# A change to a kernel

A Trainium2 kernel in raw Bass. Each change is traced through the code before it is run; then its result is given, and at the end why.

## The inputs

From the reference program:

~~~python
D_MODEL = 1024
BATCH = 1
SEQ = 512
DEPTH = 2
N_BRANCHES = 4
BRANCH_WIDTH = D_MODEL // 4
HEAD_DIM = 64
N_HEADS = BRANCH_WIDTH // HEAD_DIM
HGRN_CHUNK = 64
IDX_HEADS = 8
IDX_DIM = 32
TOPK_MAX = 256
Q_BLOCK = 128
ROPE_THETA = 10000.0
RWKV_W_LORA = 32
RWKV_A_LORA = 32
RWKV_V_LORA = 32
RWKV_G_LORA = 64
RWKV_COLS = 3 * BRANCH_WIDTH + RWKV_W_LORA + RWKV_A_LORA + RWKV_G_LORA
D_FF = 4 * D_MODEL
NORM_EPS = 1e-6
RWKV_GN_EPS = 64e-5
MASK_VALUE = -1e30
COL_SIZES = (
    BRANCH_WIDTH, BRANCH_WIDTH, BRANCH_WIDTH, BRANCH_WIDTH,
    BRANCH_WIDTH, BRANCH_WIDTH, BRANCH_WIDTH,
    IDX_HEADS * IDX_DIM, IDX_DIM, IDX_HEADS,
    RWKV_COLS,
    BRANCH_WIDTH, BRANCH_WIDTH, BRANCH_WIDTH, N_HEADS,
    N_BRANCHES * D_MODEL,
)
IN_COLS = sum(COL_SIZES)
kernel_name = 'hybrid_gated_hgrn2_dsa_rwkv7_fox'
F32 = jnp.float32
_drawn_inputs = setup_inputs
def setup_inputs(seed: int = 0) -> dict:
    key = jax.random.key(seed)
    ks = jax.random.split(key, 32)
    W = BRANCH_WIDTH
    def nrm(k, shape, scale):
        return scale * jax.random.normal(k, shape, F32)
    def gain(k, n):
        return 1.0 + nrm(k, (DEPTH, n), 0.02)
    return {
        'x': nrm(ks[0], (BATCH, SEQ, D_MODEL), 1.0),
        'norm_mix_pre': gain(ks[1], D_MODEL),
        'norm_mix_post': gain(ks[2], D_MODEL),
        'norm_mlp_pre': gain(ks[3], D_MODEL),
        'norm_mlp_post': gain(ks[4], D_MODEL),
        'w_in': nrm(ks[5], (DEPTH, D_MODEL, IN_COLS), D_MODEL ** -0.5),
        'w_branch': nrm(ks[6], (DEPTH, N_BRANCHES, W, D_MODEL), W ** -0.5),
        'w_out': nrm(ks[7], (DEPTH, D_MODEL, D_MODEL), D_MODEL ** -0.5),
        'hgrn_lb_logits': nrm(ks[8], (DEPTH, W), 1.0),
        'hgrn_norm_w': gain(ks[9], HEAD_DIM),
        'fox_f_bias': 2.0 + nrm(ks[10], (DEPTH, N_HEADS), 0.5),
        'rwkv_mu': jax.random.uniform(ks[11], (DEPTH, RWKV_COLS), F32),
        'rwkv_w0': -3.0 + nrm(ks[12], (DEPTH, W), 1.0),
        'rwkv_w2': nrm(ks[13], (DEPTH, RWKV_W_LORA, W), 0.5 * RWKV_W_LORA ** -0.5),
        'rwkv_a0': nrm(ks[14], (DEPTH, W), 0.5),
        'rwkv_a2': nrm(ks[15], (DEPTH, RWKV_A_LORA, W), RWKV_A_LORA ** -0.5),
        'rwkv_g2': nrm(ks[16], (DEPTH, RWKV_G_LORA, W), RWKV_G_LORA ** -0.5),
        'rwkv_k_k': 0.85 + nrm(ks[17], (DEPTH, W), 0.05),
        'rwkv_k_a': 1.0 + nrm(ks[18], (DEPTH, W), 0.05),
        'rwkv_r_k': nrm(ks[19], (DEPTH, N_HEADS, HEAD_DIM), 0.1),
        'rwkv_ln_w': gain(ks[20], W),
        'rwkv_ln_b': nrm(ks[21], (DEPTH, W), 0.02),
        'rwkv_v0': nrm(ks[22], (DEPTH - 1, W), 0.5),
        'rwkv_v1': nrm(ks[23], (DEPTH - 1, W, RWKV_V_LORA), W ** -0.5),
        'rwkv_v2': nrm(ks[24], (DEPTH - 1, RWKV_V_LORA, W), RWKV_V_LORA ** -0.5),
        'w_up': nrm(ks[25], (DEPTH, D_MODEL, D_FF), D_MODEL ** -0.5),
        'w_down': nrm(ks[26], (DEPTH, D_FF, D_MODEL), D_FF ** -0.5),
    }
def setup_inputs(seed=0):
    import zlib
    import numpy as np
    out = dict(_drawn_inputs(seed))
    spreads = {}
    factors = {'norm_mlp_pre': 2.72,
     'norm_mlp_post': 2.907,
     'hgrn_norm_w': 13.517,
     'rwkv_ln_w': 19.107,
     'rwkv_ln_b': 18.539,
     'norm_mix_post': 2.749,
     'fox_f_bias': 5.521,
     'rwkv_r_k': 4.058}
    for name, (base, spread) in spreads.items():
        noise = np.random.default_rng([zlib.crc32(name.encode()), seed]).standard_normal(out[name].shape)
        drawn = base * np.exp(spread * noise) if base else spread * noise
        out[name] = jnp.asarray(drawn.astype(out[name].dtype))
    for name, factor in factors.items():
        out[name] = (out[name] * factor).astype(out[name].dtype)
    return out
~~~

## The kernel

This version passes the check below. Parts that the changes do not touch are left out, as marked.

~~~python
import numpy as np
import concourse.bass as bass
from concourse import mybir
from contextlib import ExitStack
LAYERS, T, D = 2, 512, 1024
P = 128
KT = D // P
W = D // 4
HD = 64
H = W // HD
NT = T // P
FT = W // P
IH, IDIM, TOPK = 8, 32, min(256, T // 4)
# ... lines 14 to 17 left out
CH = KT * P
CHM = CH + FT * P
SLOTS, AHEAD = 4, 3
A_Q, A_F, A_I, A_G = 0, 256, 512, 768
B_Q, B_K, B_V, B_IQ, B_IK, B_IW = 1024, 1280, 1536, 1792, 2048, 2080
C_R, C_K, C_V, C_L = 2088, 2344, 2600, 2856
D_Q, D_K, D_V, D_F, GATE = 2984, 3240, 3496, 3752, 3756
SM_IK, SM_F, SM_IW = 0, 32, 64
PROJ_A = (("af", "fm", 2), ("aq", "fm", 2), ("ag", "fm", 2), ("ai", "tm", 2))
PROJ_B = (("bs", "fm", 1), ("bq", "fm", 2), ("bk", "fm", 2), ("biq", "fm", 2), ("bv", "tm", 2))
# ... lines 28 to 42 stand in the diff
TAKEN_BY = {e: [sum(x[3] == e for x in DENSE[:k + 1]) for k in range(MLP0)] for e in ("act", "dve")}
ACT0, DVE0 = TAKEN_BY["act"][-1], TAKEN_BY["dve"][-1]
UNITS = MLP0 + 16 * QUARTERS
CHUNK_OF, FIRST_OF = [], []
for k, (name, i, kind, _) in enumerate(DENSE):
    if kind == "br" and i % 4:
        CHUNK_OF.append(CHUNK_OF[-1])
# ... lines 50 to 55 left out
CHUNKS = MLP_CHUNK0 + 16 * QUARTERS
# ... lines 57 to 65 left out
END, _n = [], 0
for _, _, kind, _ in DENSE:
    _n += FT if kind == "br" else KT
    END.append(_n)
def schedule():
    reach, taken, gated = {}, {}, {}
    at = 0
    def place(key, steps, limit):
        nonlocal at
        at = max(at, min(at + steps, END[INDEX[limit]]))
        reach[key], taken[key], gated[key] = at, at - TAKE_LAG, at - GATE_LAG
    def all_of(key, last):
        nonlocal at
        end = END[INDEX[last]]
        at = max(at, end)
        reach[key], taken[key], gated[key] = at, max(end, at - TAKE_LAG), max(end, at - GATE_LAG)
    all_of("A0", ("aq", 1))
    all_of("A", ("ag", 1))
    for lv in range(8):
# ... lines 85 to 87 left out
    for c in range(NT):
        place(("a_chunk", c), FILL["a_chunk"], ("cl", 0))
    for i in range(2):
        place(("a_norm", i), FILL["a_norm"], ("cl", 0))
    all_of("B", ("bv", 1))
    for r in range(7):
        place(("b_rope", r), FILL["b_rope"], ("branch0", KT - 1))
    for i in range(3 * IH):
# ... lines 96 to 129 stand in the diff
                ("foxb", 1), ("mu", 7), ("w0", 2), ("a0", 2), ("kk", 2), ("ka", 2), ("rk", 2), ("lnw", 2),
                ("lnb", 2), ("v0", 2), ("flag", 1)):
    PC[name] = _n
    _n += n
NPAR = _n
PAR = NPAR + 256 + 64 + 256
CC, _n = {}, 0
for name, n in (("ones", P), ("eps", 1), ("ident", P), ("blk", P), ("roth", P), ("roti", P), ("rep", P), ("reprot", P),
                ("cneg", P), ("slt", P), ("sle", P), ("sgt", P), ("sel", H), ("seg", T)):
    CC[name] = _n
    _n += n
NCON = _n
NHEAD = P + 1
LEVELS = [2 ** i for i in range(7)]
# ... lines 144 to 181 left out
        self.handle, self.name, self.per_layer, self.count = handle, name, per_layer, 0
    def at(self, layer, k):
        return self.handle, layer * self.per_layer + k
    def up(self, times=1):
        self.count += times
        return self.handle, 1
def trunk_kernel(nc, x_in, wproj, wmerge, wrest, par_in, con_in, mask_in, rope_in, out):
# ... lines 189 to 191 left out
    MUL, ADD, SUB = ALU.mult, ALU.add, ALU.subtract
    ctx = ExitStack()
    with ctx:
        def sb(name, shape, dt=f32):
            return ctx.enter_context(nc.sbuf_tensor(name, shape, dt))
# ... lines 197 to 203 left out
        whi = sb("w_hi", [P, SLOTS, CH], f32r)
        wlo0 = nc.sbuf_base
        wraw = sb("w_raw", [P, SLOTS, CH])
        assert nc.sbuf_base == wlo0 + SLOTS * CH * 4
        wlo = nc.alloc_sbuf_tensor_at("w_lo", [P, SLOTS, CH], f32r, offset=wlo0)
        wsp = [whi, wlo]
        slab0 = nc.sbuf_base
        slab = sb("slab", [P, 20, FT * T])
# ... lines 212 to 217 left out
        con = sb("con", [P, NCON])
        msk = sb("msk", [P, 2 * len(LEVELS) * P], u8)
        par = sb("par", [P, PAR])
# ... lines 221 to 224 left out
        st = sb("st", [P, FT, HD])
        lb = sb("lb", [P, 2, FT])
        col = sb("col", [P, 8, 8])
# ... lines 228 to 231 left out
        def S(i, half=None):
            v = slab[:, i, :].rearrange("p (t n) -> p t n", t=FT)
            return v if half is None else v[:, half, :]
        def C(name, lo=0, hi=P, n=P):
            return con[lo:hi, CC[name]:CC[name] + n]
        def pcol(name, i=0, lo=0, hi=P):
            return par[lo:hi, PC[name] + i:PC[name] + i + 1]
# ... lines 239 to 262 left out
        once = ctx.enter_context(nc.semaphore("tables_loaded"))
        ones_loaded = ctx.enter_context(nc.semaphore("ones_loaded"))
        par_first = ctx.enter_context(nc.semaphore("params_first_loaded"))
# ... lines 266 to 268 left out
        cleared = ctx.enter_context(nc.semaphore("buffers_cleared"))
# ... lines 270 to 272 left out
        w_arrived = [ctx.enter_context(nc.semaphore(f"weights_arrived_{s}")) for s in range(SLOTS)]
# ... lines 274 to 276 left out
        w_hi_done = signal("weights_hi_ready", CHUNKS)
        w_split = signal("weights_split", CHUNKS)
# ... lines 279 to 297 left out
        a_prep = signal("a_gate_logit_ready", 1)
        a_ln = signal("a_log_gate_ready", 1)
        a_sig = signal("a_sigmoids_ready", 4)
        a_diff = signal("a_decay_exponents_ready", 8)
        a_exp = signal("a_decays_ready", 9)
        a_ops = signal("a_level_operands_ready", 9)
# ... lines 304 to 310 left out
        a_st = signal("a_state_ready", NT + 1)
# ... lines 312 to 317 left out
        lb_exp = signal("bound_exps_ready", 1)
# ... lines 319 to 321 left out
        b_rope = signal("b_rope_done", 7)
        b_ix = signal("b_index_scores_ready", IH * 3)
# ... lines 324 to 387 left out
        def _(sp):
            def load(c, src):
                sp.dma_start(wraw[:, SLOT[c], :], src[:, :, 0:CH].rearrange("a p n -> (a p) n")).then_inc(w_arrived[SLOT[c]], 16)
            def load_branch(c, src):
                sp.dma_start(wraw[:, SLOT[c], :].rearrange("p (a n) -> p a n", a=4), src[:, :, CH:CHM].rearrange("a p n -> p a n"))                    .then_inc(w_arrived[SLOT[c]], 16)
            def load_x(i):
                sp.dma_start(x[:, 2 * i:2 * i + 2, :].rearrange("p k t -> p (k t)"), x_in[:, 2 * i * T:(2 * i + 2) * T])\
# ... lines 395 to 407 stand in the diff
                    return src[bass.ds(sp.snap(layer * per_layer + at), n)]
                for c in range(SLOTS, MLP_CHUNK0):
                    name, i, kind, _ = DENSE[FIRST_OF[c]]
                    sp.wait_ge(*dense_done.at(layer, FREED_BY[BEFORE[c]] + 1))
                    if kind == "br":
                        load_branch(c, rows(wmerge, 4 * KT, int(name[-1]) * KT + i, 4))
                    elif name.startswith("gate"):
# ... lines 415 to 419 left out
                with sp.Fori(0, QUARTERS) as q:
                    for j in range(16):
                        need = sp.snap(layer * UNITS + q * 16 + (MLP0 + j - SLOTS + 1))
                        sp.wait_ge(dense_done.handle, need)
                        load(MLP_CHUNK0 + j, wrest[bass.ds(sp.snap(layer * NREST + q * 16 + (KT + j)), 1)])
                for c in range(SLOTS):
                    sp.wait_ge(*dense_done.at(layer, UNITS - SLOTS + c + 1))
                    load(CHUNKS + c, rows(wproj, -NPROJ, NPROJ + c))
            for i in range(4):
                sp.wait_ge(x_tiles.handle, KT + LAYERS * 2 * KT - KT + 2 * i + 2)
                sp.dma_start(out[:, 2 * i * T:(2 * i + 2) * T], x[:, 2 * i:2 * i + 2, :].rearrange("p k t -> p (k t)"))\
                    .then_inc(stored, 16)
            sp.wait_ge(stored, 64)
        @block.tensor
        def _(pe):
            pe.wait_ge(ones_loaded, 16)
            pe.wait_ge(cleared, 1)
            mm = pe.matmul
            with pe.Fori(0, LAYERS) as L:
# ... lines 439 to 447 left out
                def begin(d):
                    name, i, kind, _ = DENSE[d]
                    c = CHUNK_OF[d]
                    if kind == "br":
# ... lines 452 to 458 stand in the diff
                    if d >= 4:
                        taker = DENSE[d - 4][3]
                        pe.wait_ge(*{"act": act_took, "dve": dve_took}[taker].at(L, TAKEN_BY[taker][d - 4]))
                def dense(place_):
                    for s_ in range(step[0], REACH[place_]):
                        d = sum(e <= s_ for e in END)
                        name, i, kind, _ = DENSE[d]
# ... lines 466 to 503 left out
                def norm_total(j, b, first):
# ... lines 505 to 507 left out
                    mm(ps[b][:, :], C("ones"), tmp[:, (KT - 1) % 4, :], start=False, stop=True).then_inc(*sumsq.up())
                def attention(which, q, k, v, pt):
                    base = 16 * which
                    def logits(i):
# ... lines 512 to 516 left out
                        last = which == 0
# ... lines 518 to 552 left out
                pe.wait_ge(once, ONCE)
# ... lines 554 to 559 left out
                E, k_ = S(5), S(1)
                for lv in range(8):
                    dense(("a_level", lv))
                    pe.wait_ge(*a_ops.at(L, lv + 1))
                    for b in range(4):
                        lo = (b % 2) * HD
                        if lv:
                            pe.wait_ge(*a_sc_used.at(L, (lv - 1) * NT + b + 1))
# ... lines 568 to 579 left out
                pe.wait_ge(*a_ops.at(L, 9))
# ... lines 581 to 592 left out
                pe.wait_ge(*act_took.at(L, TAKEN_BY["act"][INDEX[("ai", 1)]]))
                for c in range(NT):
                    pe.wait_ge(*a_st.at(L, c + 1))
# ... lines 596 to 692 left out
                tm = [slab[:, i, :].rearrange("p (c n) -> p c n", c=NT) for i in (1, 2, 4)]
                LTm, MTm, RBm, RKm, X_, XT_, R_, *PPs = c_halves
                for c in range(NT):
# ... lines 696 to 712 left out
                    for lv in range(1, 7):
                        if lv > 1:
                            pe.wait_ge(*c_xxu.at(L, 11 * c + 2 * (lv - 1)))
# ... lines 716 to 721 left out
                        pe.wait_ge(*c_ppu.at(L, 6 * c + lv))
# ... lines 723 to 767 left out
                for t in range(FT):
                    mm(ps[4 + t][:, :], C("blk"), S(3, t), start=True, stop=True).then_inc(*c_mean.up())
                dense(("c_norm", 0))
                for t in range(FT):
# ... lines 772 to 774 left out
                    mm(ps[6 + t][:, :], C("blk"), S(5, t), start=True, stop=True).then_inc(*c_var.up())
# ... lines 776 to 789 left out
                pe.wait_ge(*act_took.at(L, TAKEN_BY["act"][INDEX[("dv", 1)]]))
# ... lines 791 to 794 left out
                def quarter(q, times, extra=lambda j: None):
                    def unit(j, k, src):
                        return product3(ps[j % 4][:, :], weights(MLP_CHUNK0 + j, k), [v[:, k, :] for v in src], k == 0, k == KT - 1)
                    def ready(j):
                        pe.wait_ge(*w_split.at(L, q * 16 + (MLP_CHUNK0 + j + 1)))
# ... lines 800 to 816 left out
                def eps_term(j):
                    if j == 10:
                        pe.wait_ge(*xsummed.at(L, KT - 1))
                        mm(ps[4][:, :], C("ones"), xsq[:, 0, :], start=True, stop=True).then_inc(*sumsq.up())
# ... lines 821 to 825 left out
                quarter(QUARTERS - 1, 1, eps_term)
                norm_total(3, 5, False)
        @block.scalar
        def _(act):
            fn = act.activation
# ... lines 831 to 851 stand in the diff
                    fn(whi[:, SLOT[c], :], wraw[:, SLOT[c], :], ACT.Copy).then_inc(*w_hi_done.up(times))
                def copy(o_, scale=1.0):
                    return lambda b_: fn(o_, b_, ACT.Copy, scale=scale)
                def tokens(slab_i, i):
                    return copy(slab[:, slab_i, i * T:(i + 1) * T])
# ... lines 857 to 863 left out
                def forget(i):
                    fn(S(1, i), S(2, i), ACT.Sigmoid, scale=-1.0)
                    fn(S(2, i), S(2, i), ACT.Sigmoid).then_inc(*a_sig.up())
                def out_gate(i):
                    fn(S(19, i), S(3, i), ACT.Sigmoid).then_inc(*a_sig.up())
                to_sbuf = {"ai": lambda i: tokens_rstd(4, i),
# ... lines 870 to 873 left out
                           "dv": lambda i: tokens(12, i)}
                place = [0]
                def gate_free(n, m):
                    g = n * 2 + m // 4 - 1
                    if g >= 0:
                        n_, m_ = g // 2, g % 2 * 4 + m % 4
                        if n_:
# ... lines 881 to 889 stand in the diff
                        c = CHUNK_OF[d]
                        if by == "act":
                            act.wait_ge(*dense_done.at(L, d + 1))
                            b_ = ps[(BANK0 + d) % 4][:, :]
                            if name.startswith("gate"):
                                gate_free(int(name[-1]), i)
                                ins = fn(tmp[:, i % 4, :], b_, ACT.Sigmoid)
                            elif name == "out":
                                if i > 4:
                                    act.wait_ge(*added.at(L, i - 4))
                                fn(tmp[:, i % 4, :] if i else rstd[:, :], b_, ACT.Square).then_inc(*squared.up())
                                ins = fn(mix[:, i, :], b_, ACT.Copy)
                            else:
                                ins = to_sbuf[name](i)(b_)
                            ins.then_inc(*act_took.up())
                        elif name in RAW:
                            act.wait_ge(*dve_took.at(L, TAKEN_BY["dve"][d]))
                            if name == "af":
# ... lines 908 to 920 stand in the diff
                def attention(which, pt):
                    base = 16 * which
                    def transposed(i):
                        b = i // H
                        act.wait_ge(*at_tr.at(L, base + i + 1))
                        fn(S(pt + i % 4 // 2, i % 2)[:, 0:(b + 1) * P], ps[6][:, 0:(b + 1) * P], ACT.Copy)\
                            .then_inc(*at_pt.up())
                        take(("bd"[which] + "_att", i, 1))
                    for i in range(16):
# ... lines 930 to 933 left out
                        fn(buf[:, 0:n], buf[:, 0:n], ACT.Exp, scale=-1.0, bias=col[:, 1, i % 4:i % 4 + 1],
                           accum_out=col[:, 2, i % 4:i % 4 + 1]).then_inc(*at_ex.up())
# ... lines 936 to 941 left out
                def attn_out(which, b):
                    act.wait_ge(*at_pv.at(L, which * NT + b + 1))
                    if b == 0 and which:
                        act.wait_ge(*dense_done.at(L, INDEX[("branch1", KT - 1)] + 1))
                    fn(y[0][:, 1, :, b * P:(b + 1) * P], ps[7][:, b % 2 * 256:b % 2 * 256 + 256].rearrange("p (t n) -> p t n", t=FT),
                       ACT.Copy).then_inc(*y_hi.up())
                hi_part(AHEAD)
                act.wait_ge(*h_ready.at(L, KT))
                act.dma_start(par[:, :], par_in[bass.ds(L, 1)].rearrange("a p n -> (a p) n")).then_inc(par_loaded.handle, 16)
                act.dma_start(npre[:, :], par_in[bass.ds(act.snap(L * -1 + (LAYERS - 1)), 1), :, PC["pre"]:PC["pre"] + KT]
                              .rearrange("a p n -> (a p) n")).then_inc(par_loaded.handle, 16)
                par_loaded.count += 32
# ... lines 954 to 959 stand in the diff
                for m in range(4):
                    norm_hi(m)
# ... lines 962 to 975 stand in the diff
                fn(slab[:, 5, :], slab[:, 5, :], ACT.Exp).then_inc(*a_exp.up())
                act.wait_ge(*a_ops.at(L, 9))
                act.dma_start(slab[:, 1:3, :].rearrange("p a n -> p (a n)"), rope_in).then_inc(rope_in_.handle, 16)
                rope_in_.count += 16
                kh_ = slab[:, 7, :].rearrange("p (c n) -> p c n", c=NT)
                for c in range(NT):
                    act.wait_ge(*a_tr.at(L, c + 1))
                    fn(kh_[:, c, :], ps[4][:, 0:256], ACT.Copy).then_inc(*a_tr_used.up())
                    take(("a_keys", c + 1))
                for c in range(NT):
                    act.wait_ge(*a_o.at(L, c + 1))
                    fn(S(18)[:, :, c * P:(c + 1) * P], ps[5][:, 0:256].rearrange("p (t n) -> p t n", t=FT), ACT.Copy)\
                        .then_inc(*a_o_used.up())
                    take(("a_chunk", c))
                act.wait_ge(*a_o_used.at(L, NT))
# ... lines 991 to 996 stand in the diff
                take("B")
                take(("b_rope", 0))
                act.wait_ge(*b_iwt.at(L, 1))
                fn(iw[:, :, :], ps[7][:, :].rearrange("p (t n) -> p t n", t=NT)[:, :, SM_IW:SM_IW + IH], ACT.Copy,
                   scale=1.0 / 16.0).then_inc(*b_iwc.up())
                for r in range(1, 7):
                    take(("b_rope", r))
                n_ix = 0
                for b in range(1, NT):
                    for j in range(IH):
                        n = (b + 1) * P
                        act.wait_ge(*b_ix.at(L, n_ix + 1))
# ... lines 1009 to 1019 left out
                for i_ in range(4):
# ... lines 1021 to 1024 left out
                    else:
                        ins = fn(S(3, t), ps[4 + i_ % 4][:, :], ACT.Sigmoid, bias=pcol("a0", t))
                    ins.then_inc(*c_sg.up())
                take(("c_prep", 0))
                act.wait_ge(*c_vh.at(L, 1))
                fn(S(11, 0)[0:32, :], ps[6][0:32, :], ACT.Copy).then_inc(*c_vhc.up())
                take(("c_prep", 1))
                for t in range(FT):
# ... lines 1033 to 1038 stand in the diff
                act.wait_ge(*c_ex.at(L, 1))
                fn(slab[:, 6, :], slab[:, 1, :], ACT.Exp)
                fn(slab[:, 8, :], slab[:, 1, :], ACT.Exp, scale=-1.0)
                fn(slab[:, 7, :], slab[:, 2, :], ACT.Exp)
                fn(col[:, 3, :], col[:, 4, :], ACT.Exp).then_inc(*c_exd.up())
                take(("c_prep", 3))
# ... lines 1045 to 1050 left out
                for c in range(NT):
                    take(("c_mask", c))
                    for k_ in range(11):
                        act.wait_ge(*c_xx.at(L, 11 * c + k_ + 1))
                        n = LEVELS[k_ // 2 + 1]
                        tgt, bk, side = (X_, 5, 0) if k_ % 2 == 0 and k_ < 10 else (XT_, 6, 1)
                        fn(halves(tgt, n, side), packed(ps[bk][:, 0:256], n), ACT.Copy).then_inc(*c_xxu.up())
# ... lines 1058 to 1062 left out
                    fn(rhs_[:, :, 1, :], ps[4][:, 0:P].rearrange("p (t v) -> p t v", v=HD), ACT.Copy).then_inc(*c_bu.up())
                    take(("c_out", c, 0))
                    act.wait_ge(*c_u.at(L, c + 1))
                    fn(R_[:, 256:512], ps[5][:, 0:256], ACT.Copy).then_inc(*c_uu.up())
                    take(("c_out", c, 1))
                    act.wait_ge(*c_y.at(L, c + 1))
                    fn(S(3)[:, :, c * P:(c + 1) * P], ps[6][:, 0:256].rearrange("p (t n) -> p t n", t=FT), ACT.Copy)\
                        .then_inc(*c_yu.up())
                    take(("c_out", c, 2))
                take(("c_norm", 0))
                act.wait_ge(*c_cen.at(L, 1))
# ... lines 1074 to 1083 stand in the diff
                fn(s5, s5, ACT.Ln, bias=C("ones", SM_F, SM_F + H, 1)).then_inc(*d_ln.up())
                take(("d_prep", 0))
                for h in range(H):
                    act.wait_ge(*d_bc.at(L, h + 1))
                    fn(S(14 + h // 2, h % 2), ps[4 + h][:, :], ACT.Copy).then_inc(*d_bcu.up())
                take(("d_prep", 1))
# ... lines 1090 to 1100 left out
                def split_ahead(q, j, times):
# ... lines 1102 to 1104 left out
                    act.wait_ge(w_arrived[s_], L * (16 * LOADS[s_]) + q * 64 + 16 * (LOADED[c] + 4 * ((j + AHEAD) // 16)))
                    fn(whi[:, s_, :], wraw[:, s_, :], ACT.Copy).then_inc(*w_hi_done.up(times))
                def relu_and_split(q, j, times):
                    split_ahead(q, j, times)
                    if j < 8:
                        act.wait_ge(*dense_done.at(L, q * 16 + (MLP0 + j + 1)))
# ... lines 1111 to 1121 left out
                norm_rstd(4, 5)
                act.wait_ge(*par_loaded.at(L, 32))
                for m in range(KT):
                    act.wait_ge(*x_tiles.at(L, 2 * KT + m + 1))
                    split_x(m, u[0], "npre")
# ... lines 1127 to 1134 stand in the diff
                    pool.wait_ge(*w_hi_done.at(L, c + 1))
                    s_ = SLOT[c]
                    pool.tensor_tensor(wlo[:, s_, :], wraw[:, s_, :], whi[:, s_, :].bitcast(f32), SUB).then_inc(*w_split.up())
                def add_square(j, m):
                    first = j // 2 * (KT - 2)
# ... lines 1140 to 1142 left out
                    pool.tensor_tensor(rstd[:, :], rstd[:, :], tmp[:, m % 4, :], ADD).then_inc(*added.up())
                first_out = CHUNK_OF[INDEX[("out", 0)]]
                for c in range(AHEAD, MLP_CHUNK0 + AHEAD):
# ... lines 1146 to 1148 left out
                    for d in range(MLP0):
                        name, m, kind, _ = DENSE[d]
                        if kind == "br" and name != "branch0" and CHUNK_OF[d] == c - AHEAD:
                            pool.wait_ge(*product.at(L, TAKEN_BY["dve"][d]))
                            pool.tensor_tensor(acc[:, m, :], acc[:, m, :], tmp[:, m % 4, :], ADD).then_inc(*merged.up())
# ... lines 1154 to 1156 left out
                def lo_ahead(q, j, times):
                    s_ = (j + AHEAD) % SLOTS
                    pool.wait_ge(*w_hi_done.at(L, q * 16 + (MLP_CHUNK0 + j + AHEAD + 1)))
                    pool.tensor_tensor(wlo[:, s_, :], wraw[:, s_, :], whi[:, s_, :].bitcast(f32), SUB)\
                        .then_inc(*w_split.up(times))
# ... lines 1162 to 1164 left out
                for j in range(16):
                    lo_ahead(QUARTERS - 1, j, 1)
                    if j < KT - 1:
                        if j:
                            pool.wait_ge(*xsummed.at(L, j))
                        pool.tensor_tensor(xsq[:, 0, :], xsq[:, 0, :], xsq[:, j + 1, :], ADD).then_inc(*xsummed.up())
# ... lines 1171 to 1173 left out
        def _(dve):
            tt, ts, stt = dve.tensor_tensor, dve.tensor_scalar, dve.scalar_tensor_tensor
            def link(ins, sig=dve_step):
                ins.then_inc(*sig.up())
                dve.wait_ge(*sig.at(L, sig.count))
            dve.wait_ge(cleared, 1)
            dve.wait_ge(par_first, 16)
            for i in range(4):
                dve.wait_ge(x_loaded[i], 16)
                dve.sem_inc(x_tiles.handle, 2)
                for m in (2 * i, 2 * i + 1):
# ... lines 1185 to 1190 stand in the diff
            dve.tensor_copy(msk[:, :], slab[:, 4:6, :].rearrange("p a n -> p (a n)")[:, 0:NM]).then_inc(masks_ready, 1)
            dve.wait_ge(masks_ready, 1)
            with dve.Fori(0, LAYERS) as L:
                def carry_wait():
                    dve.sem_inc(carrier, 1)
                def norm_raw(m):
                    if m >= 4:
                        dve.wait_ge(*h_norm.at(L, m - 3))
                    stt(tmp[:, m % 4, :], x[:, m, :], pcol("pre", m), rstd[:, :], MUL, MUL).then_inc(*h_raw.up())
                def norm_lo(m):
                    dve.wait_ge(*h_norm_hi.at(L, m + 1))
                    tt(hn[1][:, m, :], tmp[:, m % 4, :], hn[0][:, m, :].bitcast(f32), SUB).then_inc(*h_norm.up())
                def residual_enter(j, src, gain, part, split_gain, first):
                    dve.wait_ge(*rstd_done.at(L, j))
                    base = dve_step.count
                    def add(m):
                        dve.wait_ge(*dve_step.at(L, base + m + 1))
                        tt(x[:, m, :], x[:, m, :], src[:, m, :], ADD).then_inc(*x_tiles.up())
# ... lines 1209 to 1212 left out
                    for m in range(KT + 2):
                        if m < KT:
                            stt(src[:, m, :], src[:, m, :], pcol(gain, m), rstd[:, :], MUL, MUL).then_inc(*dve_step.up())
# ... lines 1216 to 1219 left out
                def split(src, hi, lo, sig):
                    link(dve.tensor_copy(hi, src))
                    tt(lo, src, hi.bitcast(f32), SUB).then_inc(*sig.up())
                place = [0]
                def gated(place_):
                    while place[0] < MLP0 and END[place[0]] <= GATED_TO[place_]:
                        d = place[0]
                        name, m, kind, _ = DENSE[d]
                        if kind == "br":
                            n, g_ = int(name[-1]), tmp[:, m % 4, :]
                            dve.wait_ge(*dense_done.at(L, d + 1))
                            dve.wait_ge(*act_took.at(L, TAKEN_BY["act"][INDEX[(f"gate{n}", m)]]))
# ... lines 1232 to 1238 left out
                def blocks(ap, n):
                    return ap.rearrange("p (b two n) -> p b two n", two=2, n=n)
                def taken_raw(name, i):
                    d = INDEX[(name, i)]
                    b_ = ps[(BANK0 + d) % 4][:, :]
                    dve.wait_ge(*dense_done.at(L, d + 1))
                    if name == "aq":
                        ins = stt(S(0, i), b_, HD ** -0.5, rstd[:, :], MUL, MUL)
                    else:
                        ins = tt(S(2 if name == "af" else 3, i), b_, rstd[:, :], MUL)
                    ins.then_inc(*dve_took.up())
                dve.wait_ge(*par_loaded.at(L, 32))
                lb0, lb1 = par[:, PC["lb0"]:PC["lb0"] + FT], par[:, PC["lb1"]:PC["lb1"] + FT]
                link(tt(col[:, 5, 0:2], lb1, lb0, ALU.max))
# ... lines 1253 to 1287 stand in the diff
                    bb, ee = blocks(b_, n), blocks(E, n)
                    nb = FT * T // (2 * n)
# ... lines 1290 to 1298 stand in the diff
                            tt(heads(AT[c]), heads(ps[4 + c][:, :]), over_heads(C("ident")), MUL).then_inc(*a_sc_used.up())
                        else:
                            carry_wait()
                            n_ = LEVELS[lv - 1]
# ... lines 1303 to 1314 stand in the diff
                dve.wait_ge(*a_exp.at(L, 9))
                link(dve.tensor_copy(col[:, 3, :], slab[:, 6, :].rearrange("p (b n) -> p b n", n=P)[:, :, P - 1]))
                tt(slab[:, 6, :], slab[:, 6, :], q_, MUL)
                tt(slab[:, 5, :], slab[:, 5, :], k_, MUL).then_inc(*a_ops.up())
                dve.wait_ge(*a_sig.at(L, 4))
# ... lines 1320 to 1335 left out
                dve.wait_ge(*act_took.at(L, TAKEN_BY["act"][INDEX[("bv", 1)]]))
# ... lines 1337 to 1369 left out
                for r in range(TOPK // 8):
                    for b in range(1, NT):
                        n = (b + 1) * P
                        sc = scores(b)
                        carry_wait()
                        ins = dve.max(col[:, b, :], sc)
                    link(ins)
                    carry_wait()
# ... lines 1378 to 1388 left out
                def softmax(which, bias):
                    base = 16 * which
                    def out_lo(b):
                        dve.wait_ge(*y_hi.at(L, which * NT + b + 1))
                        tb = slice(b * P, (b + 1) * P)
                        tt(y[1][:, 1, :, tb], ps[7][:, b % 2 * 256:b % 2 * 256 + 256].rearrange("p (t n) -> p t n", t=FT),
                           y[0][:, 1, :, tb].bitcast(f32), SUB).then_inc(*at_o.up())
                    def probs(i):
# ... lines 1397 to 1400 left out
                        ts(buf, buf, col[:, 6, i % 4:i % 4 + 1], None, MUL).then_inc(*at_p.up())
                    for i in range(16):
# ... lines 1403 to 1408 left out
                        carry_wait()
# ... lines 1410 to 1422 left out
                dve.wait_ge(*act_took.at(L, TAKEN_BY["act"][INDEX[("cl", 0)]]))
# ... lines 1424 to 1439 left out
                for t in range(FT):
                    carry_wait()
                    link(dve.tensor_tensor_scan(S(1, t), con[:, CC["seg"]:CC["seg"] + T], S(2, t), 0.0, MUL, ADD))
# ... lines 1443 to 1447 left out
                for t in range(FT):
                    stt(S(0, t), S(12, t), pcol("rk", t), S(13, t), MUL, MUL).then_inc(*c_sq.up())
# ... lines 1450 to 1487 left out
                for c in range(NT):
# ... lines 1489 to 1494 left out
                    for i in range(6):
# ... lines 1496 to 1501 left out
                        else:
                            carry_wait()
                            m0 = len(LEVELS) * P
# ... lines 1505 to 1595 left out
def pack_weights(inputs):
# ... lines 1597 to 1600 left out
    proj, merge, rest = [], [], []
# ... lines 1602 to 1609 left out
        for name, _, n in PROJ_A + PROJ_B + PROJ_C + PROJ_D:
# ... lines 1611 to 1620 left out
def pack_params(inputs):
    par = np.zeros((LAYERS, P, PAR), np.float32)
# ... lines 1623 to 1645 left out
def kernel(**inputs):
# ... lines 1647 to 1649 left out
    proj, merge, rest = pack_weights(inputs)
    con, msk, rope = constants()
# ... lines 1652 to 1661 left out
~~~

## The check

Each version is built for the chip and then run in the instruction-level simulator with its race detector on. The run must end, and the outputs must be finite and agree with the reference within bounds. A version can fail by a data race, a semaphore race, a deadlock, NaN or inf, wrong values, a read of memory that it has not written, or a refusal by the build. The simulator fills memory that was never written with NaN and refuses most reads of bytes that still belong to an earlier tile.

## Change 1, to the kernel above

~~~diff
--- before.py
+++ after.py
@@ -28,15 +28,15 @@
 PROJ_C = (("cr", "fm", 2), ("ck", "fm", 2), ("cv", "fm", 2), ("cl", "fm", 1))
 PROJ_D = (("dq", "fm", 2), ("dk", "fm", 2), ("dv", "tm", 2))
 RAW = ("af", "aq", "ag", "ai")
-DENSE = []
-for proj, gates in ((PROJ_A + PROJ_B + PROJ_C, (0, 1)), (PROJ_D, (2, 3))):
-    for name, kind, n in proj:
-        DENSE += [(name, i, kind, "dve" if name in RAW[:3] else "act") for i in range(n)]
-    for n in gates:
-        for m0 in (0, 4):
-            DENSE += [(f"gate{n}", m, "fm", "act") for m in range(m0, m0 + 4)]
-            DENSE += [(f"branch{n}", m, "br", "dve") for m in range(m0, m0 + 4)]
-DENSE += [("out", m, "fm", "act") for m in range(KT)]
+UNIT = {name: (kind, "dve" if name in RAW[:3] else "act") for name, kind, _ in PROJ_A + PROJ_B + PROJ_C + PROJ_D}
+UNIT.update({f"gate{n}": ("fm", "act") for n in range(4)}, out=("fm", "act"))
+UNIT.update({f"branch{n}": ("br", "dve") for n in range(4)})
+ORDER = [(name, 0, n) for name, _, n in PROJ_A + PROJ_B + PROJ_C]
+ORDER += [("gate0", 0, 4), ("branch0", 0, 4), ("gate0", 4, 8), ("branch0", 4, 8), ("gate1", 0, 4)]
+ORDER += [("branch1", 0, 4), ("gate1", 4, 8), ("branch1", 4, 8), ("dq", 0, 2), ("dk", 0, 2), ("gate2", 0, 3)]
+ORDER += [("dv", 0, 2), ("gate2", 3, 4), ("branch2", 0, 4), ("gate2", 4, 8), ("branch2", 4, 8), ("gate3", 0, 4)]
+ORDER += [("branch3", 0, 4), ("gate3", 4, 8), ("branch3", 4, 8), ("out", 0, KT)]
+DENSE = [(name, i) + UNIT[name] for name, i0, i1 in ORDER for i in range(i0, i1)]
 MLP0 = len(DENSE)
 BANK0 = -MLP0 % 4
 INDEX = {(n, i): k for k, (n, i, _, _) in enumerate(DENSE)}
@@ -96,34 +96,40 @@
         place(("b_ix", i), FILL["b_ix"], ("branch0", KT - 1))
     for r in range(TOPK // 8):
         place(("b_topk", r), FILL["b_topk"], ("branch0", KT - 1))
+    taken[("b_topk", TOPK // 8 - 1)] = at
+    held = at
     for i in range(16):
         for n in range(2):
-            place(("b_att", i, n), FILL["b_att"][n], ("branch0", KT - 1))
-    all_of("C", ("cl", 0))
-    place("c_start", FILL["c_start"], ("branch1", KT - 1))
+            place(("b_att", i, n), FILL["b_att"][n], ("gate1", 3))
+            taken[("b_att", i, n)] = held
+    all_of("C", ("gate1", 3))
+    place("c_start", FILL["c_start"], ("gate2", 2))
     for i in range(4):
-        place(("c_prep", i), FILL["c_prep"][i], ("branch1", KT - 1))
+        place(("c_prep", i), FILL["c_prep"][i], ("gate2", 2))
     for c in range(NT):
-        place(("c_mask", c), FILL["c_mask"], ("dk", 1))
+        place(("c_mask", c), FILL["c_mask"], ("gate2", 2))
         for lv in range(1, 7):
             for n in range(2):
-                place(("c_level", c, lv, n), FILL["c_level"][n], ("dk", 1))
+                place(("c_level", c, lv, n), FILL["c_level"][n], ("gate2", 2))
         for i in range(3):
-            place(("c_out", c, i), FILL["c_out"][i], ("dk", 1))
+            place(("c_out", c, i), FILL["c_out"][i], ("gate2", 2))
     for i in range(2):
         place(("c_norm", i), FILL["c_norm"], ("dv", 1))
-    all_of("D", ("dv", 1))
+    all_of("D", ("gate2", 3))
     for i in range(2):
-        place(("d_prep", i), FILL["d_prep"], ("branch2", KT - 1))
+        place(("d_prep", i), FILL["d_prep"], ("gate3", 3))
+    taken[("d_prep", 1)] = at
+    held = at
     for i in range(16):
         for n in range(2):
-            place(("d_att", i, n), FILL["d_att"][n], ("branch2", KT - 1))
+            place(("d_att", i, n), FILL["d_att"][n], ("gate3", 3))
+            taken[("d_att", i, n)] = held
     all_of("rest", ("out", KT - 1))
     return reach, taken, gated
 TAKE_LAG, GATE_LAG = 4, 2
 FILL = {"a_level": (8, 8, 8, 8, 8, 8, 8, 8), "a_keys": 2, "a_chunk": 2, "a_norm": 4, "b_rope": 2, "b_ix": 1, "b_topk": 5,
-        "b_att": (1, 1), "c_start": 8, "c_prep": (2, 2, 0, 12), "c_mask": 3, "c_level": (1, 1), "c_out": (2, 2, 2), "c_norm": 4,
-        "d_prep": 20, "d_att": (0, 0)}
+        "b_att": (1, 1), "c_start": 8, "c_prep": (2, 2, 4, 20), "c_mask": 2, "c_level": (1, 1), "c_out": (1, 1, 1), "c_norm": 4,
+        "d_prep": 20, "d_att": (1, 1)}
 REACH, TAKEN_TO, GATED_TO = schedule()
 PC, _n = {}, 0
 for name, n in (("pre", 8), ("post", 8), ("mpre", 8), ("mpost", 8), ("hgw", 1), ("lb0", 2), ("lb1", 2),
@@ -395,13 +401,13 @@
                     .then_inc(x_loaded[i], 16)
             NM = 2 * len(LEVELS) * P
             load_x(0)
-            load(0, wproj[0:1])
-            load_x(1)
-            load(1, wproj[1:2])
-            for i in (2, 3):
+            for c in range(2):
+                load(c, wproj[c:c + 1])
+            for i in range(1, 4):
                 load_x(i)
             for c in (2, 3):
                 load(c, wproj[c:c + 1])
+            sp.dma_start(con[:, NHEAD:NCON], con_in[:, NHEAD:NCON]).then_inc(once, 16)
             sp.dma_start(slab[:, 4:6, :].rearrange("p a n -> p (a n)")[:, 0:NM], mask_in).then_inc(masks_loaded, 16)
             with sp.Fori(0, LAYERS) as layer:
                 def rows(src, per_layer, at, n=1):
@@ -452,7 +458,7 @@
                         n = int(name[-1])
                         if i == 0:
                             pe.wait_ge(*(y_ready.at(L, n // 2 + 1) if n % 2 == 0 else at_o.at(L, (n // 2 + 1) * NT)))
-                    if kind == "tm":
+                    if kind == "tm" or d == 0:
                         c += i == 0
                     if d == FIRST_OF[CHUNK_OF[d]]:
                         pe.wait_ge(*w_split.at(L, c + 1))
@@ -831,21 +837,20 @@
             def link(ins, sig=act_step):
                 ins.then_inc(*sig.up())
                 act.wait_ge(*sig.at(L, sig.count))
+            act.dma_start(par[:, 0:NPAR], par_in[0:1, :, 0:NPAR].rearrange("a p n -> (a p) n")).then_inc(par_first, 16)
             act.dma_start(con[:, 0:NHEAD], con_in[:, 0:NHEAD]).then_inc(ones_loaded, 16)
-            act.dma_start(par[:, :], par_in[0:1].rearrange("a p n -> (a p) n")).then_inc(par_first, 16)
-            act.dma_start(con[:, NHEAD:NCON], con_in[:, NHEAD:NCON]).then_inc(once, 16)
+            act.preload_act_table_set("natural_log_exp_and_others")
             act.wait_ge(par_first, 16)
-            act.wait_ge(cleared, 1)
             def split_x(m, hi, gain):
                 fn(hi[:, m, :], x[:, m, :], ACT.Copy, scale=gain_col(gain, m)).then_inc(*h_hi.up())
                 fn(xsq[:, m, :], x[:, m, :], ACT.Square).then_inc(*squared.up())
             for m in range(KT):
                 act.wait_ge(x_tiles.handle, m + 1)
                 fn(u[0][:, m, :], x[:, m, :], ACT.Copy, scale=pcol("pre", m)).then_inc(h_hi.handle, 1)
+                for c in {0: (0, 1), 5: (2,)}.get(m, ()):
+                    act.wait_ge(w_arrived[c], 16)
+                    fn(whi[:, c, :], wraw[:, c, :], ACT.Copy).then_inc(w_hi_done.handle, 1)
                 fn(xsq[:, m, :], x[:, m, :], ACT.Square).then_inc(squared.handle, 1)
-                if m in (1, 3, 5):
-                    act.wait_ge(w_arrived[m // 2], 16)
-                    fn(whi[:, m // 2, :], wraw[:, m // 2, :], ACT.Copy).then_inc(w_hi_done.handle, 1)
             with act.Fori(0, LAYERS) as L:
                 def hi_part(c, times=1):
                     act.wait_ge(w_arrived[SLOT[c]], L * (16 * LOADS[SLOT[c]]) + 16 * LOADED[c])
@@ -881,9 +886,10 @@
                             act.wait_ge(*merged.at(L, (n_ - 1) * KT + m_ + 1))
                         else:
                             act.wait_ge(*product.at(L, TAKEN_BY["dve"][INDEX[("branch0", m_)]]))
+                split_at = [0]
                 def take(place_):
-                    take_steps(TAKEN_TO[place_])
-                def take_steps(steps):
+                    take_steps(TAKEN_TO[place_], REACH[place_] - TAKE_LAG)
+                def take_steps(steps, split_steps=0):
                     while place[0] < MLP0 and END[place[0]] <= steps:
                         d = place[0]
                         name, i, kind, by = DENSE[d]
@@ -908,13 +914,21 @@
                                 forget(i)
                             elif name == "ag":
                                 out_gate(i)
-                        if c and (d + 1 == MLP0 or CHUNK_OF[d + 1] > c if kind != "br" else d == FIRST_OF[c]):
+                        place[0] += 1
+                        split_to(place[0])
+                    while split_at[0] < MLP0 and END[split_at[0]] <= split_steps:
+                        split_to(split_at[0] + 1)
+                def split_to(last):
+                    for d in range(split_at[0], last):
+                        c = CHUNK_OF[d]
+                        if c and (d == FIRST_OF[c] if DENSE[d][2] == "br" else d + 1 == MLP0 or CHUNK_OF[d + 1] > c):
                             hi_part(c + AHEAD)
-                        place[0] += 1
+                    split_at[0] = max(split_at[0], last)
                 def norm_hi(m):
                     act.wait_ge(*h_raw.at(L, m + 1))
                     fn(hn[0][:, m, :], tmp[:, m % 4, :], ACT.Copy).then_inc(*h_norm_hi.up())
                 def norm_rstd(j, b=4, **bias):
+                    act.preload_act_table_set("natural_log_exp_and_others")
                     act.wait_ge(*sumsq.at(L, j))
                     link(fn(rstd[:, :], ps[b][:, :], ACT.Ln, scale=1.0 / D, **bias))
                     fn(rstd[:, :], rstd[:, :], ACT.Exp, scale=-0.5).then_inc(*rstd_done.up())
@@ -954,6 +968,10 @@
                 norm_rstd(1, bias=C("eps", n=1))
                 act.wait_ge(*lb_in.at(L, 1))
                 fn(col[:, 7, 0:4], col[:, 6, 0:4], ACT.Exp).then_inc(*lb_exp.up())
+                take_steps(END[INDEX[("aq", 0)]])
+                act.preload_act_table_set("natural_log_exp_and_others")
+                act.wait_ge(*a_prep.at(L, 1))
+                fn(S(2), S(2), ACT.Ln).then_inc(*a_ln.up())
                 take("A0")
                 act.wait_ge(*rstd_tr.at(L, 1))
                 fn(rstd_t[:, :], ps[7][:, :].rearrange("p (t n) -> p t n", n=P)[:, :, 0], ACT.Copy).then_inc(*rstd_col.up())
@@ -962,14 +980,17 @@
                 take_steps(END[INDEX[("ag", 0)]])
                 for m in range(4, KT):
                     norm_hi(m)
+                take_steps(END[INDEX[("ag", 1)]])
+                act.preload_act_table_set("natural_log_exp_and_others")
+                E = slab[:, 5, :]
+                act.wait_ge(*a_diff.at(L, 1))
+                fn(E, E, ACT.Exp).then_inc(*a_exp.up())
                 take("A")
-                act.wait_ge(*a_prep.at(L, 1))
-                fn(S(2), S(2), ACT.Ln).then_inc(*a_ln.up())
-                E = slab[:, 5, :]
                 take(("a_level", 0))
                 for lv in range(1, 8):
-                    act.wait_ge(*a_diff.at(L, lv))
-                    fn(E, E, ACT.Exp).then_inc(*a_exp.up())
+                    if lv > 1:
+                        act.wait_ge(*a_diff.at(L, lv))
+                        fn(E, E, ACT.Exp).then_inc(*a_exp.up())
                     take(("a_level", lv))
                 act.wait_ge(*a_diff.at(L, 8))
                 fn(slab[:, 6, :], slab[:, 2, :], ACT.Exp).then_inc(*a_exp.up())
@@ -991,6 +1012,7 @@
                 for t in range(FT):
                     fn(S(19, t), S(18, t), ACT.Square).then_inc(*a_sq.up())
                 take(("a_norm", 0))
+                act.preload_act_table_set("natural_log_exp_and_others")
                 act.wait_ge(*a_var.at(L, 1))
                 link(fn(slab[:, 0, :], slab[:, 0, :], ACT.Ln))
                 fn(slab[:, 0, :], slab[:, 0, :], ACT.Exp, scale=-0.5).then_inc(*a_r.up())
@@ -1033,6 +1055,7 @@
                     act.wait_ge(*c_vg.at(L, t + 1))
                     fn(S(6, t), ps[4 + t][:, :], ACT.Sigmoid, bias=pcol("v0", t)).then_inc(*c_vgs.up())
                 take(("c_prep", 2))
+                act.preload_act_table_set("natural_log_exp_and_others")
                 act.wait_ge(*c_kkv.at(L, 1))
                 link(fn(slab[:, 5, :], slab[:, 5, :], ACT.Ln))
                 fn(slab[:, 5, :], slab[:, 5, :], ACT.Exp, scale=-0.5).then_inc(*c_kkr.up())
@@ -1074,10 +1097,12 @@
                 for t in range(FT):
                     fn(S(5, t), S(3, t), ACT.Square).then_inc(*c_csq.up())
                 take(("c_norm", 1))
+                act.preload_act_table_set("natural_log_exp_and_others")
                 act.wait_ge(*c_vv.at(L, 1))
                 link(fn(slab[:, 5, :], slab[:, 5, :], ACT.Ln))
                 fn(slab[:, 5, :], slab[:, 5, :], ACT.Exp, scale=-0.5).then_inc(*c_rr.up())
                 take("D")
+                act.preload_act_table_set("natural_log_exp_and_others")
                 act.wait_ge(*d_abs.at(L, 1))
                 s5 = S(13, 0)[SM_F:SM_F + H, :]
                 link(fn(s5, s5, ACT.Exp, scale=-1.0))
@@ -1127,8 +1152,10 @@
         @block.gpsimd
         def _(pool):
             pool.memset(v1st[:, :, :], 0.0).then_inc(cleared, 1)
-            for c in range(AHEAD):
+            for c in (1, 2):
                 pool.wait_ge(w_hi_done.handle, c + 1)
+                if c == 2:
+                    pool.wait_ge(w_split.handle, 2)
                 pool.tensor_tensor(wlo[:, c, :], wraw[:, c, :], whi[:, c, :].bitcast(f32), SUB).then_inc(w_split.handle, 1)
             with pool.Fori(0, LAYERS) as L:
                 def lo_part(c):
@@ -1185,6 +1212,9 @@
                     dve.wait_ge(h_hi.handle, m + 1)
                     stt(u[1][:, m, :], x[:, m, :], pcol("pre", m), u[0][:, m, :].bitcast(f32), MUL, SUB)\
                         .then_inc(h_ready.handle, 1)
+                    if m == 0:
+                        dve.wait_ge(w_hi_done.handle, 1)
+                        tt(wlo[:, 0, :], wraw[:, 0, :], whi[:, 0, :].bitcast(f32), SUB).then_inc(w_split.handle, 1)
             dve.wait_ge(once, ONCE)
             dve.wait_ge(masks_loaded, 16)
             NM = 2 * len(LEVELS) * P
@@ -1253,35 +1283,36 @@
                 tt(col[:, 6, 0:2], lb0, col[:, 5, 0:2], SUB)
                 tt(col[:, 6, 2:4], lb1, col[:, 5, 0:2], SUB).then_inc(*lb_in.up())
                 dve.wait_ge(*rstd_done.at(L, 1))
-                for name in ("af", "aq"):
-                    for i in range(2):
-                        taken_raw(name, i)
+                for i in range(2):
+                    taken_raw("af", i)
+                dve.wait_ge(*lb_exp.at(L, 1))
+                link(tt(col[:, 5, 2:4], col[:, 7, 0:2], col[:, 7, 2:4], ADD))
+                link(dve.reciprocal(col[:, 5, 4:6], col[:, 5, 2:4]))
+                link(stt(lb[:, 0, :], col[:, 7, 2:4], pcol("flag"), col[:, 5, 4:6], MUL, MUL))
+                link(ts(lb[:, 1, :], lb[:, 0, :], -1.0, 1.0, MUL, ADD))
+                taken_raw("aq", 0)
+                dve.wait_ge(*a_sig.at(L, 2))
+                for t in range(FT):
+                    ins = ts(S(2, t), S(2, t), lb[:, 1, t:t + 1], lb[:, 0, t:t + 1], MUL, ADD)
+                link(ins)
+                ts(slab[:, 2, :], slab[:, 2, :], 2.0 ** -63, None, ALU.max).then_inc(*a_prep.up())
+                for t in range(FT):
+                    ins = ts(S(1, t), S(1, t), lb[:, 1, t:t + 1], None, MUL)
+                ins.then_inc(*a_ops.up())
+                link(dve.memset(st[:, :, :], 0.0), a_st)
+                taken_raw("aq", 1)
                 for m in range(KT):
                     norm_raw(m)
                     if m:
                         norm_lo(m - 1)
                     if m == 3:
                         taken_raw("ag", 0)
+                        dve.wait_ge(*a_ln.at(L, 1))
+                        for t in range(FT):
+                            carry_wait()
+                            link(dve.tensor_tensor_scan(S(2, t), con[:, CC["seg"]:CC["seg"] + T], S(2, t), 0.0, MUL, ADD))
                 norm_lo(KT - 1)
                 taken_raw("ag", 1)
-                dve.wait_ge(*lb_exp.at(L, 1))
-                link(tt(col[:, 5, 2:4], col[:, 7, 0:2], col[:, 7, 2:4], ADD))
-                link(dve.reciprocal(col[:, 5, 4:6], col[:, 5, 2:4]))
-                link(stt(lb[:, 0, :], col[:, 7, 2:4], pcol("flag"), col[:, 5, 4:6], MUL, MUL))
-                link(ts(lb[:, 1, :], lb[:, 0, :], -1.0, 1.0, MUL, ADD))
-                dve.wait_ge(*a_sig.at(L, 2))
-                for t in range(FT):
-                    ins = ts(S(1, t), S(1, t), lb[:, 1, t:t + 1], None, MUL)
-                ins.then_inc(*a_ops.up())
-                for t in range(FT):
-                    ins = ts(S(2, t), S(2, t), lb[:, 1, t:t + 1], lb[:, 0, t:t + 1], MUL, ADD)
-                link(ins)
-                ts(slab[:, 2, :], slab[:, 2, :], 2.0 ** -63, None, ALU.max).then_inc(*a_prep.up())
-                link(dve.memset(st[:, :, :], 0.0), a_st)
-                dve.wait_ge(*a_ln.at(L, 1))
-                for t in range(FT):
-                    carry_wait()
-                    link(dve.tensor_tensor_scan(S(2, t), con[:, CC["seg"]:CC["seg"] + T], S(2, t), 0.0, MUL, ADD))
                 b_, E, q_, k_ = (slab[:, i, :] for i in (2, 5, 0, 1))
                 AT = [slab[:, 16 + c // 2, (c % 2) * T:(c % 2 + 1) * T] for c in range(NT)]
                 def exponents(n):
@@ -1290,9 +1321,15 @@
                     beta = bb[:, :, 0, n - 1:n].to_broadcast([P, nb, n])
                     tt(ee[:, :, 0, :], beta, bb[:, :, 0, :], SUB)
                     tt(ee[:, :, 1, :], bb[:, :, 1, :], beta, SUB).then_inc(*a_diff.up())
+                def operands(lv):
+                    n = LEVELS[lv]
+                    exponents(n)
+                    dve.wait_ge(*a_exp.at(L, lv + 1))
+                    ee = blocks(E, n)
+                    tt(ee[:, :, 0, :], ee[:, :, 0, :], blocks(k_, n)[:, :, 0, :], MUL)
+                    tt(ee[:, :, 1, :], ee[:, :, 1, :], blocks(q_, n)[:, :, 1, :], MUL).then_inc(*a_ops.up())
+                operands(0)
                 for lv in range(8):
-                    if lv < 7:
-                        n = LEVELS[lv]
                     for c in range(NT):
                         dve.wait_ge(*a_sc.at(L, lv * NT + c + 1))
                         if lv == 0:
@@ -1303,12 +1340,8 @@
                             dve.copy_predicated(halves(AT[c], n_, 1).rearrange("p (h b) n -> p h b n", h=H),
                                                 level_half(0, lv - 1, n_, 1), packed(ps[4 + c][:, 0:256], n_)
                                                 .rearrange("p (h b) n -> p h b n", h=H)).then_inc(*a_sc_used.up())
-                    if lv < 7:
-                        exponents(n)
-                        dve.wait_ge(*a_exp.at(L, lv + 1))
-                        ee = blocks(E, n)
-                        tt(ee[:, :, 0, :], ee[:, :, 0, :], blocks(k_, n)[:, :, 0, :], MUL)
-                        tt(ee[:, :, 1, :], ee[:, :, 1, :], blocks(q_, n)[:, :, 1, :], MUL).then_inc(*a_ops.up())
+                    if 0 < lv < 7:
+                        operands(lv)
                 bc = b_.rearrange("p (b n) -> p b n", n=P)
                 tt(slab[:, 5, :].rearrange("p (b n) -> p b n", n=P), bc[:, :, P - 1:P].to_broadcast([P, FT * NT, P]), bc, SUB)\
                     .then_inc(*a_diff.up())
~~~

### Trace

1. Hunks in order.
 - DENSE is rebuilt from ORDER: gate1 0-3 now precede branch1, dv sits between gate2 2 and gate2 3.
 - `schedule()`: new limits, `held`, frozen `taken` for b_att and d_att; FILL for c_* and d_att changes, b_topk stays 5.
 - SP prologue: weights 0 and 1 go ahead of x 1-3; the `con` tail moves to SP (`once`).
 - PE `begin`: the w_split wait for d == 0 is raised by one.
 - Act prologue: par load cut to NPAR columns, `cleared` wait removed, table preload added, whi splits moved.
 - `take` gains `split_steps`/`split_to`, so hi_part can run apart from taking.
 - Act and DVE A stage: a_prep, a_ln, scan and operands(0) come earlier; preloads in several places.
 - Pool prologue splits chunks 1 and 2; DVE splits chunk 0.

2. Can w_split be met by the wrong increment? Pool's chunk 1 waits only `w_hi_done.handle, 2`, so value 1 may come from Pool or from DVE. No printed wait asks for 1: PE's d = 0 has c = 0 + 1 and waits for 2, which needs both. Pool's chunk 2 does `pool.wait_ge(w_split.handle, 2)` before its own increment, so 3 cannot stand in for 2. wlo shares bytes with wraw, so DVE's write of slot 0 is in place; `dve.wait_ge(w_hi_done.handle, 1)` puts it behind Act's read of wraw and hence behind w_arrived[0]. Closed.

3. Prologue order: Act at m = 0 waits for x_tiles 1, writes u, then waits for w_arrived 0 and 1, which SP issues without condition. DVE at m = 0 waits for h_hi 1 and w_hi_done 1, both from those Act lines. Act's m = 2 needs x_tiles 3, from DVE's i = 1, after h_hi 2, which Act gives at m = 1. No cycle. The par columns past NPAR are reloaded by `par[:, :]` inside the loop, and the printed prologue reads only "pre". C("eps") lies in the NHEAD part, and norm_rstd follows sumsq from a PE that waited for ones_loaded. v1st is cleared by Pool; the printed prologue of Act does not touch it, and DVE and PE still wait.

4. A stage: could a_ln, now inside the norm loop, deadlock? DVE does af0, af1, lb, aq0, waits a_sig 2, gives a_prep, then aq1, then norms 0-3 and waits a_ln. Act gives lb_exp, takes af0, af1, aq0, waits a_prep, gives a_ln, then take("A0") needs aq1, which DVE took without a_ln. norm_hi 0-3 follow, so DVE's norm_lo 2 is met. For E: DVE's operands(0) gives a_diff 1 after ag1; Act takes ag1 and then waits a_diff 1. a_ops counts k as 1, operands 0 to 6 as 2 to 8, the last as 9; PE's `a_ops.at(L, lv + 1)` matches. Whether another buffer overlays slab 5 lies in lines left out.

5. The frozen takes need numbers. END (KT = 8 per unit, 2 per branch): A is d0-7 to 64, B d8-16 to 136, C d17-23 to 192. gate0 0-3 is d24-27 (200 to 224), branch0 0-3 d28-31 (226 to 232), gate0 4-7 d32-35 (240, 248, 256, 264), branch0 4-7 d36-39 (266 to 272), gate1 0-3 d40-43 (280 to 304).

6. Now `at`. all_of("A", ("ag", 1)) gives 48. Eight a_levels of 8 add at most 64: 112. The a_keys lines are left out, but Act uses a_keys 1 to 4, so with index 0 there are five places of 2: 122. a_chunk adds 8 and a_norm 8: 138. B needs at least 136. b_rope 7 × 2 gives 152, b_ix 24 gives 176. TOPK is 128, so b_topk has 16 rounds of 5: 80, giving 256. Four a_keys places would give 254. So `held` is 254 or 256; reaching 264 would need eighteen steps of a_keys.

7. What does Act take at held = 256? `END[place[0]] <= steps` admits d34 (256) and refuses d35, gate0 7 (264). During attention every `take(("bd"[which] + "_att", i, 1))` passes `TAKEN_TO` = held. Its second loop, to REACH - TAKE_LAG, only calls split_to, whose body is hi_part; `place[0]` does not move. So d35 stays in its PSUM bank until a later take, "C", whose place in the schedule is after the sixteen attention rounds.

8. What does PE need meanwhile? b_att adds 32 single steps up to 288, under the limit 304. `dense` runs s_ up to REACH. At s_ = 270, d = sum(e <= 270) = 39, branch0 7. `begin(39)`: d >= 4, taker = DENSE[35][3] = "act", so PE waits for act_took to include d35. Reach passes 270 when 256 + 2i + n + 1 = 271: i = 7, n = 0. For held = 254 it is worse: d38 waits for d34, also refused.

9. Can Act get past on its own? For i = 7 and onward it waits `at_tr.at(L, base + i + 1)` and exp inputs that come from PE's logits. Sixteen rounds remain unfinished, and the buffers printed (`col[:, 1, i % 4 ...]`, `S(pt + i % 4 // 2, i % 2)`) rotate over four, so PE cannot have supplied all sixteen before blocking at i = 7. PE holds for Act's take of d35, Act holds for PE's rounds. DVE meets the same thing: GATED_TO = reach - 2, so at reach 274 `gated` would wait for act_took of gate0 7.

10. Does the old code show why this is new? There `taken` for b_att was at - TAKE_LAG, rising with i, and the limit was branch0 7: at reach 268 it let Act take d35, before d39 opened at 270. With the new lines that motion is gone.

11. The D side for comparison: all_of D gives 432, d_prep 20 + 20 gives 472, which is END of gate2 7 (d73), so held = 472 takes it. d_att reaches 504, d80 at most; d77 waits for d73, taken; d78 to d80 wait for d74 to d76, which DVE takes. This side holds. C: 304 + 8 + 28 + 4 × 17 = 408, gate2 2's END; it closes. Only the b side falls short, by one gate unit.

12. The new preloads: each precedes Ln or Exp in a set that the Trainium skill, on ScalarE's activation LUTs, lists as holding both exp and ln. No wrong result follows from them.

13. Weighing: the semaphore sharing on w_split and the moved A stage close on printed lines. The frozen take in b_att leaves gate0 7 untaken while PE's branch0 7 waits for it, on every schedule, in layer 0. Uncertainty remains only in the left-out a_keys lines and any hidden take in the attention. The forecast is a deadlock among PE, Act and DVE, midway through the first attention.

Verdict before the run: it deadlocks (chance of passing: 13 in 100).

### Result

The version deadlocked.

~~~text
DeadlockException: Deadlock detected!
simulate(): machine quiescent with 13 timeline(s) still parked — deadlock:
  Core 0: PE waits for ACT, ACT waits for PE.
  The program has branches, so an instruction said to be still to come may never run.
  Core 0: PE is stuck at I-3764 (Matmult, kernel.py:447): act_took_dense (Sem122) is 25 and must be >= 26. ACT I-8878 (Activation, kernel.py:865) adds 1 on each pass of its loop, and ACT is stuck in that loop at I-9687; 63 more instructions would add to it.
  Core 0: ACT is stuck at I-9687 (Activation, kernel.py:940): probs_transposed (Sem174) is 7 and must be >= 8. PE I-3550 (Matmult, kernel.py:550) adds 1 on each pass of its loop, and PE is stuck in that loop at I-3764; 31 more instructions would add to it.
  Core 0: DVE is stuck at I-18915 (FusedRegOps, just before kernel.py:1262): dense_done (Sem119) is 39 and must be >= 40. PE I-1687 (Matmult, kernel.py:449) adds 1 on each pass of its loo
~~~

## Trying a fix

Steps 7 and 8 found it: PE's act_took_dense 25 against 26 is gate0 7, END 264, beyond `held` = 256; Act's probs_transposed 7 against 8 is round 7. A repair must bring `held` to 264 or more before Exp begins; six steps per `b_topk` round do.

~~~diff
--- before.py
+++ after.py
@@ -128,5 +128,5 @@
     return reach, taken, gated
 TAKE_LAG, GATE_LAG = 4, 2
-FILL = {"a_level": (8, 8, 8, 8, 8, 8, 8, 8), "a_keys": 2, "a_chunk": 2, "a_norm": 4, "b_rope": 2, "b_ix": 1, "b_topk": 5,
+FILL = {"a_level": (8, 8, 8, 8, 8, 8, 8, 8), "a_keys": 2, "a_chunk": 2, "a_norm": 4, "b_rope": 2, "b_ix": 1, "b_topk": 6,
         "b_att": (1, 1), "c_start": 8, "c_prep": (2, 2, 4, 20), "c_mask": 2, "c_level": (1, 1), "c_out": (1, 1, 1), "c_norm": 4,
         "d_prep": 20, "d_att": (1, 1)}
~~~

Sixteen rounds of six raise 176 to 272, the END of branch0 7, so all of gate0 is taken before the frozen rounds. The 32 attention steps end at 304, gate1 3's limit; gate1 0 to 3 then need only banks that DVE frees. The D side already holds at 472. The left-out `b_topk` takes and any later fault hidden by this deadlock remain the risk; a pass is likely. Chance of passing: 85 in 100.

The patched version passed the check.

The run confirms that sixteen extra steps cure the fault with the frozen takes kept; the patched version was not run on a chip. By the count eight would do, though that was not run, so the patch carries more margin than needed, in a `FILL` value that the change had left alone. "A repair must" in the try is too strong: holding the attention's reach at 270 or below, so that PE does not open d39 before the freeze ends, would meet the rule as well; that was not run either. Steps 256 to 271 move from attention to the top-k rounds. The forecast guesses at left-out `b_topk` takes: PE now opens d39 in the last top-k round, so Act has to take d35 there, in lines that are not printed. The D side needs no mending, though 472 leaves no spare step.

## Why change 1 failed

The rule: while Act's limit is frozen, each unit that PE opens must find the unit four places earlier already taken, or due to an engine that is not frozen. The limit of the frozen rounds is `gate1` 3, d43, so Act must already have taken its units before d40, and d35 is the last of them that Act owns. In the failing version the 32 steps would end at 288, `gate1` 1, d41, and d35 is still the last.

Before the change, the three two-step `branch0` units between d35 and d39 left six steps from d35's END to d39's opening, and a lag of `TAKE_LAG` = 4 fitted inside them. The waits are in the program itself, so a chip would hang too: the Trainium skill, on debugging hangs, names unsatisfiable waits as a cause.

The trace in hindsight. The trace's forecast was right, and steps 6 to 8 decided it. Step 6 rested on left-out `a_keys` lines; the count of 25 in the message rules out its 254, under which d34 would also be untaken.

Step 1 errs in "gate1 0-3 now precede branch1": they preceded it in the old `DENSE` too, and the new `ORDER` moves only `dv`, from before `gate2` 0 to between `gate2` 2 and 3.

Step 9 errs twice. "Sixteen rounds remain unfinished": seven transposes were done, so nine rounds remained. "`gated` would wait for act_took of gate0 7": `gated` first waits for dense_done, and DVE stood there at 39 of 40.

Step 4's unseen overlay of slab 5 did no harm in the run: the patched version differs from the failing one only in `FILL["b_topk"]` and has the same A stage. Step 11's D side recounts correctly: `held` 472 takes d73.

To carry over. When a schedule freezes how far one engine may drain PSUM banks while another keeps filling them, compare the frozen limit with the END of every unit that the frozen engine must drain and whose bank the filler reuses before the freeze ends.
